# A change to a kernel

A Trainium2 kernel in Tile for eight cores. Each change is traced through the code before it is run; then its result is given, and at the end why.

## The inputs

From the reference program:

~~~python
D_MODEL = 1024
BATCH = 1
SEQ = 1024
DEPTH = 1
GRID_W = 64
D_MIX = D_MODEL
GDN_WIDTH = D_MIX // 2
NA_WIDTH = D_MIX - GDN_WIDTH
GDN_HEAD_DIM = 128
GDN_HEADS = GDN_WIDTH // GDN_HEAD_DIM
NA_HEAD_DIM = 64
NA_HEADS = NA_WIDTH // NA_HEAD_DIM
CONV_WIDTH = 5
GDN_CHUNK = 64
GDN_CONV_CH = 3 * GDN_WIDTH
NA_WIN_R = 8
NA_WIN_C = 16
NA_QBLK_C = 16
NA_KSPAN_C = NA_QBLK_C + NA_WIN_C
D_FF = 4 * D_MODEL
DEEPNORM_ALPHA = (2 * DEPTH) ** 0.25
DEEPNORM_BETA = (8 * DEPTH) ** -0.25
LN_EPS = 1e-5
RMS_EPS = 1e-6
SPLIT_POINTS = (3 * GDN_WIDTH, 4 * GDN_WIDTH, 4 * GDN_WIDTH + 2 * GDN_HEADS, 4 * GDN_WIDTH + 4 * GDN_HEADS)
D_IN = 4 * GDN_WIDTH + 4 * GDN_HEADS + 3 * NA_WIDTH
kernel_name = "hybrid_gdn_natten_deepnorm_encoder"
_first_inputs = setup_float32
_narrow_inputs = setup_float32
~~~

The reference program's inputs, by name, type and shape, before any split over the cores:

~~~text
x: bfloat16 [1, 1024, 1024]
ln_in_g: bfloat16 [1024]
ln_in_b: bfloat16 [1024]
w_in: bfloat16 [1, 1024, 3600]
conv_w: bfloat16 [1, 5, 1536]
a_log: bfloat16 [1, 2, 4]
dt_bias: bfloat16 [1, 2, 4]
gdn_norm_g: bfloat16 [1, 128]
rpb: bfloat16 [1, 8, 15, 31]
na_norm_g: bfloat16 [1, 64]
w_out: bfloat16 [1, 1024, 1024]
ln1_g: bfloat16 [1, 1024]
ln1_b: bfloat16 [1, 1024]
w1: bfloat16 [1, 1024, 4096]
b1: bfloat16 [1, 4096]
w2: bfloat16 [1, 4096, 1024]
b2: bfloat16 [1, 1024]
ln2_g: bfloat16 [1, 1024]
ln2_b: bfloat16 [1, 1024]
~~~

## The kernel

This version passes the check below. Parts that the changes do not touch are left out, as marked.

~~~python
import math
from contextlib import ExitStack
import ml_dtypes
import numpy as np
import concourse.bass as bass
from concourse import mybir
from concourse import replica_groups as rgp
F32 = mybir.dt.float32
BF = mybir.dt.bfloat16
ACT = mybir.ActivationFunctionType
ALU = mybir.AluOpType
AX = mybir.AxisListType
# ... lines 13 to 15 left out
NT = 8
# ... lines 17 to 25 left out
def _na_valid(own_reversed):
# ... lines 27 to 30 left out
    c0 = np.clip(c - 8, 0, 48)
# ... lines 32 to 46 left out
def _consts():
    i = np.arange(128)
    eye = np.eye(128)
    perm = np.stack([eye, eye[::-1]])
    lv = np.zeros((128, 7, 128))
    for n in range(7):
        b = 1 << n
        s, c = i[:, None], i[None, :]
        lv[:, n, :] = -1.0 * ((s // (2 * b) == c // (2 * b)) & ((s // b) % 2 == 0) & ((c // b) % 2 == 1))
# ... lines 56 to 63 left out
    cb = np.concatenate([eye, np.ones((128, 128)), tri, sl, neg, eye[::-1], nw, np.full((128, 128), 1.0 / 128),
                         lv.reshape(128, 896)], axis=1)
    cf = np.concatenate([tri, sl, np.ones((128, 128)), eye[::-1]], axis=1)
# ... lines 67 to 72 left out
def kernel(tc, ins, outs):
    with ExitStack() as st:
        _body(tc, ins, outs, st)
def _body(tc, ins, outs, st):
# ... lines 77 to 85 left out
    NCB = cb.shape[1]
    ET = mybir.EngineType
    pre0 = act.preload_act_table_set("natural_log_exp_and_others")
# ... lines 89 to 91 left out
    def pl(name, side, bufs=1, stack=None, **kw):
        return (stack or st).enter_context(tc.tile_pool(name=name, bufs=bufs, side=side, **kw))
    ps = st.enter_context(tc.tile_pool(name="ps", bufs=1, space=PSUM))
    P1 = pl("persist", "left")
    WB = pl("wbuf", "left", bufs=3)
    projst, mixst, lnst = ExitStack(), ExitStack(), ExitStack()
    EA = pl("early", "left", stack=projst)
    MB = pl("mixb", "right", stack=mixst)
    LN = pl("lnin", "right", stack=lnst)
    TAGS = {"A": 2, "G": 4, "N": 1, "O": 1}
    def bank(name, dt=F32, tag="A"):
        return ps.tile([128, 512 if dt == F32 else 1024], dt, name=name, tag=tag, bufs=TAGS[tag])
    def v3(ap, c=128):
        return ap.rearrange("p (a c) -> p a c", c=c)
# ... lines 106 to 109 left out
    x = ins["x"][0]
    w_in = ins["w_in"][0]
    cbt = P1.tile([128, NCB], BF, name="cbt")
    eye, ones_b, tri_b, sl_b, neg, flip = [cbt[:, 128 * i:128 * i + 128] for i in range(6)]
    nwt = cbt[:, 768:1024]
    mean_b = cbt[:, 1024:1152]
    lvm = cbt[:, 1152:2048]
    cft = P1.tile([128, 512], F32, name="cft")
    tri, sl, ones_f, flip_f = [cft[:, 128 * i:128 * i + 128] for i in range(4)]
    pm = P1.tile([128, 128], BF, name="pm")
    rowsA = P1.tile([16, 128], BF, name="rowsA")
    rowsC = P1.tile([15, 128], BF, name="rowsC")
    rows = P1.tile([NROW, 128], BF, name="rows")
    perm_rows = P1.tile([15, 15], BF, name="perm_rows")
    al2 = P1.tile([128, 16], BF, name="al2")
    WQ, WK, WV, WNQ, WNK, WNV, WAB = [128 * i for i in range(7)]
    wraw = EA.tile([128, 8, 784], BF, name="wraw")
    spq = [None]
    in_manual = [False]
    def after(ins, other):
        tc.add_manual_dep(ins.ins, other.ins.name, mybir.DependencyInfo(mybir.DependencyClass.Sync, mybir.DependencyReason.DATA), reason="order of loads")
    def spd(out, in_):
        if spq[0] is None or in_manual[0]:
            spq[0] = sp.dma_start(out=out, in_=in_)
        else:
            with tc.issue_after(spq[0].ins):
                spq[0] = sp.dma_start(out=out, in_=in_)
# ... lines 137 to 143 stand in the diff
    bmask = EA.tile([128, 3, 384], BF, name="bmask")
    strip = nc.dram_tensor("rp_strip", [2 * RL1], BF)
    dj = nc.dram_tensor("rp_cols", [2, 3, 16, 19, 32], BF)
    Zt = [[MB.tile([128, 4, 128], BF, name=f"Z{n}_{h}") for h in range(2)] for n in range(1, 7)]
    wlt = [[MB.tile([128, 4, 128], BF, name=f"wl{n}_{h}") for h in range(2)] for n in range(1, 7)]
    eye4 = eye.unsqueeze(1).to_broadcast([128, 4, 128])
    def const(name, v):
        t = P1.tile([128, 1], F32, name=name)
# ... lines 152 to 155 left out
    def early_loads():
        act.dma_start(out=cbt[:, 0:1152], in_=h_cb[:, 0:1152])
        act.dma_start(out=rowsA[0:8, :], in_=ins["ln_in_g"].rearrange("(k p) -> k p", p=128))
        act.dma_start(out=rowsA[8:16, :], in_=ins["ln_in_b"].rearrange("(k p) -> k p", p=128))
        act.dma_start(out=al2[:, 0:8], in_=ins["a_log"].rearrange("a b c -> (a b c)").partition_broadcast(128))
        act.dma_start(out=al2[:, 8:16], in_=ins["dt_bias"].rearrange("a b c -> (a b c)").partition_broadcast(128))
# ... lines 162 to 173 left out
        spd(cbt[:, 1152:NCB], h_cb[:, 1152:NCB])
# ... lines 175 to 178 left out
        spd(wz[:], w_in[:, 1536:2048].rearrange("(k p) f -> p k f", p=128))
    def vec_dmas():
        for s in (1, 2, 0):
            pool.dma_start(out=rowsC[5 * s:5 * s + 5, :], in_=ins["conv_w"][0, :, bass.ds(hd * 128 + s * 512, 128)])
        pool.dma_start(out=perm_rows[:], in_=h_rp[bass.ds(dr, 1)].rearrange("a p f -> (a p) f"))
        src = ins["rpb"].rearrange("l h r c -> l h (r c)")[0, bass.ds(hd * 2, 2), :]
        pool.dma_start(out=v3(rps[:], RL1)[:, 0:2, PAD:PAD + 465], in_=src.unsqueeze(0))
        pool.dma_start(out=rows[0:1, :], in_=ins["gdn_norm_g"][:, :])
    def vec_dmas2():
        pool.dma_start(out=rows[1:33, :], in_=ins["b1"][0].rearrange("(k p) -> k p", p=128))
        pool.dma_start(out=rows[33:34, 0:64], in_=ins["na_norm_g"][:, :])
        pool.dma_start(out=rows[33:34, 64:128], in_=ins["na_norm_g"][:, :])
        pool.dma_start(out=rows[34:42, :], in_=ins["ln1_g"][0].rearrange("(k p) -> k p", p=128))
        pool.dma_start(out=rows[42:50, :], in_=ins["ln1_b"][0].rearrange("(k p) -> k p", p=128))
    def flip_rpb():
        r4 = v3(rps[:], RL1)
# ... lines 195 to 202 left out
    def bias_dmas():
        dj0 = dj[:]
        for h in range(2):
            for ti in range(3):
                bias_last.append(spd(bias[:, h * 3 + ti, :], bass.AP(dj0.tensor, (h * 3 + ti) * 16 * 608, [[32, 8], [608, 16], [1, 384]])))
# ... lines 208 to 217 left out
    cols = P1.tile([128, 65], F32, name="cols")
    colsb = P1.tile([128, 15], BF, name="colsb")
    cols1a = P1.tile([128, 16], F32, name="cols1a")
    dg = EA.tile([128, 15, 128], BF, name="dg")
    def taps():
        pcols = bank("pcols", tag="N")
        pe.matmul(pcols[:, 0:15], lhsT=rowsC[:], rhs=perm_rows[:], start=True, stop=True)
        dve.tensor_copy(out=colsb[:], in_=pcols[:, 0:15])
        for s in (1, 2, 0):
            pool.tensor_tensor(out=dg[:, 5 * s:5 * s + 5, :], in0=eye.unsqueeze(1).to_broadcast([128, 5, 128]),
                               in1=colsb[:, 5 * s:5 * s + 5].unsqueeze(2).to_broadcast([128, 5, 128]), op=ALU.mult)
    def other_cols():
        pcols = bank("pcols2", tag="N")
        pe.matmul(pcols[:, 0:NROW], lhsT=rows[:], rhs=eye[0:NROW, 0:NROW], start=True, stop=True)
        dve.tensor_copy(out=cols[:, 15:65], in_=pcols[:, 0:NROW])
        dve.tensor_scalar(out=cols1a[:], in0=cols[:, 49:65], scalar1=ALPHA, scalar2=None, op0=ALU.mult)
    colsA = P1.tile([128, 16], F32, name="colsA")
    xT = EA.tile([128, 8, 768], BF, name="xT")
    mvs, rss, pts = {}, {}, {}
    def ln_stats(i):
# ... lines 238 to 249 left out
        act.activation(out=rs[:], in_=mv[:, 1:2], func=ACT.Ln, bias=epsln[:])
        act.activation(out=rs[:], in_=rs[:], func=ACT.Exp, scale=-0.5)
        mvs[i], rss[i] = mv, rs
    def ln_stats_act(i):
        mv = LN.tile([128, 2], F32, name=f"mv{i}")
        rs = LN.tile([128, 1], F32, name=f"rs{i}")
        jk = LN.tile([128, D], BF, name="jk", tag="jk", bufs=1)
        act.activation(out=jk[:], in_=xt[i][:], func=ACT.Copy, scale=-1.0 / D, accum_out=mv[:, 0:1])
        act.activation(out=jk[:], in_=xt[i][:], func=ACT.Square, bias=mv[:, 0:1], accum_out=mv[:, 1:2])
        act.activation(out=rs[:], in_=mv[:, 1:2], func=ACT.Ln, scale=1.0 / D, bias=epsln[:])
        act.activation(out=rs[:], in_=rs[:], func=ACT.Exp, scale=-0.5)
# ... lines 261 to 269 stand in the diff
        w = 512 if gp == 0 else 256
        per = 2 if gp == 0 else 4
        for k in range(8):
            o = (k % per) * w + a * 128
            pe.transpose(pts[gp][k // per][:, o:o + 128], xn[:, k * 128:(k + 1) * 128], pm[:])
    def ln_evac(gp, k, on_act):
# ... lines 276 to 279 left out
        if on_act:
            act.activation(out=o, in_=src, func=ACT.Identity, scale=colsA[:, k:k + 1], bias=colsA[:, 8 + k:9 + k])
        else:
            dve.tensor_scalar(out=o, in0=src, scalar1=colsA[:, k:k + 1], scalar2=colsA[:, 8 + k:9 + k], op0=ALU.mult, op1=ALU.add)
    def proj(off, lo, n, tag="A"):
        p = bank("pj", tag=tag)
# ... lines 286 to 288 left out
    hx = [EA.tile([128, 516], BF, name=f"hx{s}") for s in range(3)]
# ... lines 290 to 292 left out
    abx = P1.tile([128, 4, 16], F32, name="abx")
    ext = P1.tile([128, 4, 16], F32, name="ext")
    gbt = P1.tile([128, 4, 16], F32, name="gbt")
    nea = P1.tile([128, 8], F32, name="nea")
    gbo = P1.tile([128, 2, 4], F32, name="gbo")
    absel = P1.tile([128, 4, 2], F32, name="absel")
    absnd = P1.tile([128, 4, 2], F32, name="absnd")
    abrcv = P1.tile([128, 4, 2], F32, name="abrcv")
    SEC = (WQ, WK, WV)
    def ab_prep():
        act.activation(out=nea[:], in_=al2[:, 0:8], func=ACT.Exp)
    def ab_proj():
        p = bank("pab", tag="O")
# ... lines 306 to 308 left out
        pab = v3(p[:, 0:64], 16)
        dve.tensor_tensor(out=abx[:, :, 0:8], in0=pab[:, :, 0:8], in1=al2[:, 8:16].unsqueeze(1).to_broadcast([128, 4, 8]), op=ALU.add)
        dve.tensor_scalar(out=ext[:, :, 8:16], in0=pab[:, :, 8:16], scalar1=-1.0, scalar2=80.0, op0=ALU.mult, op1=ALU.min)
        dve.scalar_tensor_tensor(out=ext[:, :, 0:8], in0=abx[:, :, 0:8], scalar=-1.0, in1=abx[:, :, 0:8], op0=ALU.mult, op1=ALU.min)
    def ab_act():
        act.activation(out=ext[:], in_=ext[:], func=ACT.Exp)
        act.activation(out=abx[:, :, 8:16], in_=ext[:, :, 0:8], func=ACT.Ln, bias=1.0)
    def ab_fin():
# ... lines 317 to 319 left out
        dve.scalar_tensor_tensor(out=gbt[:, :, 0:8], in0=gbt[:, :, 0:8], scalar=-1.0, in1=nea[:].unsqueeze(1).to_broadcast([128, 4, 8]), op0=ALU.mult, op1=ALU.mult)
# ... lines 321 to 323 left out
        for e in range(2):
            dve.tensor_copy(out=gbo[:, e, :], in_=gbt[:, :, bass.ds(pid + 8 * e, 1)].rearrange("p a b -> p (a b)"))
    def ab_flip():
        p = bank("pabf", tag="O")
        pe.matmul(p[:, 0:8], lhsT=flip_f, rhs=absel[:].rearrange("p a b -> p (a b)"), start=True, stop=True)
        dve.tensor_copy(out=absnd[:], in_=v3(p[:, 0:8], 2)[:, ::-1, :])
    def section_proj(s):
        p = proj(SEC[s], 0, 512, tag="G")
        if s == 1:
            dve.tensor_copy(out=hx[s][:, 2:514], in_=p[:])
        else:
            act.copy(out=hx[s][:, 2:514], in_=p[:])
    xh2 = EA.tile([128, 8, 2], BF, name="xh2")
    def halo_x():
        for m in range(2):
            o = xh2[:, 4 * m:4 * m + 4, :]
            g_, b_ = [colsA[:, c + 4 * m:c + 4 * m + 4].unsqueeze(2).to_broadcast([128, 4, 2]) for c in (0, 8)]
            t = EA.tile([128, 4, 2], F32, name=f"xh2f{m}")
            dve.tensor_tensor(out=t[:], in0=v3(pts[1][m][:], 256)[:, :, 0:2], in1=g_, op=ALU.mult)
            dve.tensor_tensor(out=o, in0=t[:], in1=b_, op=ALU.add)
    def halos():
        p = bank("phalo", tag="N")
# ... lines 346 to 351 left out
    def section_conv(s):
        p = bank("pconv", tag="G")
        for tap in range(5):
            pe.matmul(p[:], lhsT=dg[:, 5 * s + tap, :], rhs=hx[s][:, tap:tap + 512], start=(tap == 0), stop=(tap == 4))
        act.activation(out=own[s][:], in_=p[:], func=ACT.Silu)
        silu[s] = dve.tensor_copy(out=snd[s][:], in_=own[s][:, ::-1])
    GBL = {}
    def sm(name, n=4, dt=F32):
        return P1.tile([128, n], dt, name=name)
    bet, exs, ngc, Es, egs = {}, {}, {}, {}, {}
    gtm = [[MB.tile([128, 4, 128], BF, name=f"gt{h}{m}", tag=f"gt{m}", bufs=1) for m in range(2)] for h in range(2)]
    def gates0(h, g, beta):
        ghb, glo = sm(f"ghb{h}", 4, BF), sm(f"glo{h}")
        first = dve.tensor_copy(out=ghb[:], in_=g)
        dve.tensor_tensor(out=glo[:], in0=g, in1=ghb[:], op=ALU.subtract)
# ... lines 367 to 373 stand in the diff
        bet[h] = beta
        return first
    def gates1(h, g):
        pgc = bank("pgc", tag="O")
        pe.matmul(pgc[:, 0:4], lhsT=tri, rhs=g, start=True, stop=True)
        pe.matmul(pgc[:, 4:8], lhsT=sl, rhs=g, start=True, stop=True)
        pe.matmul(pgc[:, 8:12], lhsT=ones_f, rhs=g, start=True, stop=True)
        ex, negc = sm(f"ex{h}", 12), sm(f"negc{h}")
        E_, eg = MB.tile([128, 4, 128], BF, name=f"E{h}"), MB.tile([128, 4, 128], BF, name=f"eg{h}")
        gh, gl = v2(gtm[h][0][:]), v2(gtm[h][1][:])
        p = bank("pdt", tag="G")
        pe.matmul(p[:], lhsT=sl_b, rhs=gh, start=True, stop=False)
        pe.matmul(p[:], lhsT=sl_b, rhs=gl, start=False, stop=False)
        pe.matmul(v3(p[:]), lhsT=eye, rhs=neg.unsqueeze(1).to_broadcast([128, 4, 128]), start=False, stop=True)
        act.activation(out=ex[:], in_=pgc[:, 0:12], func=ACT.Exp)
        act.activation(out=v2(E_[:]), in_=p[:], func=ACT.Exp)
        p = bank("pgb", tag="G")
        pe.matmul(p[:], lhsT=ones_b, rhs=gh, start=True, stop=False)
        pe.matmul(p[:], lhsT=ones_b, rhs=gl, start=False, stop=True)
        last = act.activation(out=v2(eg[:]), in_=p[:], func=ACT.Exp)
        dve.tensor_scalar(out=negc[:], in0=ex[:, 0:4], scalar1=-1.0, scalar2=None, op0=ALU.mult)
        exs[h], ngc[h], Es[h], egs[h] = ex, negc, E_, eg
        return last
    OWN = P1.tile([128, 8, 128], BF, name="OWN")
    xaT = P1.tile([128, 8, 128], BF, name="xaT")
    zs = P1.tile([128, 512], BF, name="zs")
# ... lines 400 to 411 stand in the diff
        return own[s][:] if h == 0 else rcv[s][:]
    ss = P1.tile([128, 16], F32, name="ss")
    bp, kds, rinv = sm("bp", 8), sm("kds", 8), sm("rinv", 8)
    rk = sm("rk", 8)
    sqs = {}
    def sumsq_a(s, h):
        sq = sqs[s, h] = MB.tile([128, 512], BF, name="sq", tag="sq", bufs=2)
        dve.tensor_tensor(out=sq[:], in0=hs_(s, h), in1=hs_(s, h), op=ALU.mult)
    def sumsq_b(s, h, col):
        sq = sqs[s, h]
        p = bank("pss", tag="N")
        for i in range(4):
            pe.matmul(p[:, i:i + 1], lhsT=sq[:, i * 128:(i + 1) * 128], rhs=ones_b[:, 0:1], start=True, stop=True)
        dve.tensor_scalar(out=ss[:, col:col + 4], in0=p[:, 0:4], scalar1=RMS_EPS if s == 1 else 0.0, scalar2=None, op0=ALU.add)
    def sumsq(s, h, col):
        sumsq_a(s, h)
        sumsq_b(s, h, col)
# ... lines 429 to 435 stand in the diff
        p = pkk[h] = bank("pkk", tag="G")
        for i in range(4):
            pe.matmul(p[:, i * 128:(i + 1) * 128], lhsT=ch(1, 4 * h + i), rhs=ch(1, 4 * h + i), start=True, stop=True)
    vT = MB.tile([128, 12, 64], BF, name="vT")
    def na_v():
        p = proj(WNV, 0, 512, tag="G")
        act.copy(out=v2(vT[:, 0:8, :]), in_=p[:])
# ... lines 443 to 448 left out
    if True:
# ... lines 450 to 456 left out
        pcolA = bank("pcolA", tag="A")
        pe.matmul(pcolA[:, 0:16], lhsT=rowsA[:], rhs=eye[0:16, 0:16], start=True, stop=True)
        dummy = bank("dummy", tag="O")
        def warm(n):
            for _ in range(n):
                pe.matmul(dummy[:], lhsT=eye, rhs=cbt[:, 0:512], start=True, stop=True)
        warm(8)
# ... lines 464 to 466 left out
        ln_apply(0)
        warm(2)
        ln_stats_act(2)
        ln_stats(3)
        ln_apply(1)
        warm(3)
        ln_stats(4)
        ln_apply(2)
        ln_apply(3)
        flip_rpb()
        taps()
        warm(1)
# ... lines 479 to 489 left out
        act.preload_act_table_set("silu_and_others")
        ln_apply(4)
        halo_x()
        ab_fin()
        section_proj(0)
        ab_flip()
# ... lines 496 to 512 stand in the diff
        return rgp.CoreAddress.from_physical(dst), rgp.get_dma_mask_from_physical(src, dst)
    with tc.collective(replica_groups=GROUPS, shared_outs=[abrcv[:]] + [r_[:] for r_ in rcv], sems=4, stream="pair", alternate_barrier_sems=True) as cc:
        cnt = None
        for arm in tc.SwitchCoreId([ET.Pool], n=128):
# ... lines 517 to 520 left out
            cc.remote_dma(abrcv[:], absnd[:], remote_sem=cc.sems[3], **kw)
            for s in (1, 2, 0):
                cc.remote_dma(rcv[s][:], snd[s][:], remote_sem=cc.sems[s], **kw)
        cc.wait_inc(cc.sems[3], cnt, acquire=[abrcv[:]])
        for s in (1, 2, 0):
            cc.wait_inc(cc.sems[s], cnt, acquire=[rcv[s][:]])
    rcvd = P1.tile([128, 1], BF, name="rcvd")
    wout = P1.tile([128, 8, 1024], BF, name="wout")
    w1v = ins["w1"][0].rearrange("(k p) f -> p k f", p=128)
    w2v = ins["w2"][0].rearrange("(k p) f -> p k f", p=128)
    w1c, w2c = [], []
    def load_w(P, which, c):
        if which == 1:
            t = P.tile([128, 8, 512], BF, name=f"w1c{c}", tag="wc")
            spd(t[:], w1v[:, :, c * 512:(c + 1) * 512])
            w1c.append(t)
        else:
            t = P.tile([128, 4, 1024], BF, name=f"w2c{c}", tag="wc")
            spd(t[:], w2v[:, 4 * c:4 * c + 4, :])
            w2c.append(t)
    lnst.close()
    GB = pl("gdn", "right", stack=mixst, reuse_waits="tile")
    def t1k(name, **kw):
        return GB.tile([128, 4, 128], BF, name=name, **kw)
    def lev(n):
        return lvm[:, n * 128:(n + 1) * 128].unsqueeze(1).to_broadcast([128, 4, 128])
    def pp(ap, n):
        return ap.rearrange("p (i m b) -> p i m b", i=4, b=1 << n)
# ... lines 549 to 551 left out
    kd = [t1k(f"kd{h}") for h in range(2)]
    pq = [t1k(f"pq{h}") for h in range(2)]
    qd = [t1k(f"qd{h}") for h in range(2)]
    igl = [t1k(f"igl{h}") for h in range(2)]
    MT = [t1k(f"MT{h}") for h in range(2)]
    QP = [t1k(f"QP{h}") for h in range(2)]
    r = [GB.tile([128, 4, 256], BF, name=f"r{h}") for h in range(2)]
    uw = [GB.tile([128, 4, 256], BF, name=f"uw{h}") for h in range(2)]
    def start_wt(h):
        p = pkk[h]
        for i in range(4):
            dve.scalar_tensor_tensor(out=wt[h][:, i, :], in0=p[:, i * 128:(i + 1) * 128], scalar=bp[:, 4 * h + i:4 * h + i + 1],
                                     in1=Es[h][:, i, :], op0=ALU.mult, op1=ALU.mult)
        dve.tensor_tensor(out=XT[h][:], in0=wt[h][:], in1=lev(0), op=ALU.mult)
        dve.tensor_tensor(out=XT[h][:], in0=XT[h][:], in1=eye4, op=ALU.add)
        for n in range(1, 7):
            e = dve if n in (1, 2) else pool
            e.tensor_tensor(out=part(wlt[n - 1][h][:], n, 1), in0=part(wt[h][:], n, 1), in1=part(lev(n), n, 1), op=ALU.mult)
    def start_x(h):
        p = bank("pxt", BF, tag="G")
        for i in range(4):
            pe.transpose(p[:, i * 128:(i + 1) * 128], XT[h][:, i, :], eye)
        act.copy(out=X[h][:], in_=v3(p[:, 0:512]))
    def lz(n, h):
        Z = Zt[n - 1][h]
        p = bank("pZ", tag="G")
        pe.matmul(pp(p[:, 0:256], n), lhsT=eye, rhs=part(eye4, n, 0), start=True, stop=False)
        for i in range(4):
            pe.matmul(p[:, i * 64:(i + 1) * 64].rearrange("p (m b) -> p m b", b=1 << n), lhsT=wlt[n - 1][h][:, i, :], rhs=part(X[h][:], n, 0)[:, i], start=False, stop=(i == 3))
        act.copy(out=part(Z[:], n, 0), in_=pp(p[:, 0:256], n))
    def lx(n, h):
        Z = Zt[n - 1][h]
        if n < 6:
            px = bank("pX", tag="G")
# ... lines 586 to 588 left out
        p = bank("pXT", tag="G")
        for i in range(4):
            pe.matmul(p[:, i * 64:(i + 1) * 64].rearrange("p (m b) -> p m b", b=1 << n), lhsT=Z[:, i, :], rhs=part(XT[h][:], n, 1)[:, i], start=True, stop=True)
        act.copy(out=part(XT[h][:], n, 1), in_=pp(p[:, 0:256], n))
    def keys(h):
        c4 = slice(4 * h, 4 * h + 4)
        dve.tensor_tensor(out=kds[:, c4], in0=bp[:, c4], in1=exs[h][:, 4:8], op=ALU.mult)
        act.activation(out=rk[:, c4], in_=ss[:, c4], func=ACT.Ln)
        act.activation(out=rinv[:, c4], in_=rk[:, c4], func=ACT.Exp, scale=0.5)
        p = bank("pkt", BF)
        p2 = bank("pvt", BF)
        for i in range(4):
            pe.transpose(p[:, i * 128:(i + 1) * 128], ch(1, 4 * h + i), eye)
        for i in range(4):
            pe.transpose(p2[:, i * 128:(i + 1) * 128], ch(2, 4 * h + i), eye)
        dve.tensor_tensor(out=r[h][:, :, 128:256], in0=v3(p[:, 0:512]), in1=bc(ngc[h][:]), op=ALU.mult)
        for i in range(4):
            act.activation(out=r[h][:, i, 0:128], in_=p2[:, i * 128:(i + 1) * 128], func=ACT.Copy, scale=rinv[:, 4 * h + i:4 * h + i + 1])
        dve.tensor_tensor(out=kd[h][:], in0=v3(p[:, 0:512]), in1=bc(kds[:, c4]), op=ALU.mult)
    def queries(h):
        p = bank("pkq", tag="G")
        for i in range(4):
            pe.matmul(p[:, i * 128:(i + 1) * 128], lhsT=ch(1, 4 * h + i), rhs=ch(0, 4 * h + i), start=True, stop=True)
        for i in range(4):
            dve.scalar_tensor_tensor(out=pq[h][:, i, :], in0=p[:, i * 128:(i + 1) * 128], scalar=bp[:, 4 * h + i:4 * h + i + 1],
                                     in1=Es[h][:, i, :], op0=ALU.mult, op1=ALU.mult)
        pool.tensor_tensor(out=v2(qd[h][:]), in0=hs_(0, h), in1=v2(egs[h][:]), op=ALU.mult)
        pool.tensor_tensor(out=igl[h][:], in0=eye4, in1=bc(exs[h][:, 8:12]), op=ALU.mult)
    def fin_uw(h):
        for i2 in range(2):
            p = bank("puw", tag="G")
            for a in range(2):
# ... lines 621 to 630 stand in the diff
            pe.matmul(p[:, i * 128:(i + 1) * 128], lhsT=uw[h][:, i, 128:256], rhs=kd[h][:, i, :], start=True, stop=True)
        dve.tensor_tensor(out=MT[h][:], in0=v3(p[:]), in1=igl[h][:], op=ALU.add)
        p = bank("pQ", tag="G")
        for i in range(4):
            pe.matmul(p[:, i * 128:(i + 1) * 128], lhsT=uw[h][:, i, 128:256], rhs=pq[h][:, i, :], start=True, stop=True)
        dve.tensor_tensor(out=QP[h][:], in0=v3(p[:]), in1=qd[h][:], op=ALU.add)
    SGW = 132
    sg = GB.tile([128, 8, SGW], BF, name="sg")
    nas = GB.tile([128, 8, 128], BF, name="nas")
# ... lines 640 to 665 stand in the diff
    vx = MB.tile([128, 12, 256], BF, name="vx")
    ona = GB.tile([128, 512], BF, name="ona")
    onav = v3(ona[:], 64)
    def na_bias():
        for h in range(2):
            for ti in range(3):
                pool.tensor_tensor(out=bias[:, 3 * h + ti, :], in0=bias[:, 3 * h + ti, :], in1=bmask[:, ti, :], op=ALU.add)
    def na_k():
        p = proj(WNK, 0, 512, tag="G")
        act.copy(out=v2(nk[:, 0:8, :]), in_=p[:])
    def na_q():
        p = proj(WNQ, 0, 512)
        act.activation(out=nq[:].rearrange("p j (r c) -> p r j c", c=16), in_=p[:].rearrange("p (r j c) -> p r j c", j=4, c=16), func=ACT.Copy, scale=0.125)
    def na_k2():
        p = proj(WNK, 512, 256)
        act.copy(out=v2(nk[:, 8:12, :]), in_=p[:, 0:256])
    def na_v2():
        p = proj(WNV, 512, 256)
        act.copy(out=v2(vT[:, 8:12, :]), in_=p[:, 0:256])
# ... lines 685 to 688 left out
    def na_vx():
        pool.memset(vx[:, :, 64:192], 1.0)
        for b0, nb in ((0, 8), (8, 4)):
            p = bank("pvx", BF)
            for b in range(nb):
                pe.transpose(p[:, b * 128:(b + 1) * 128], vblk[:, (b0 + b) // 4, (b0 + b) % 4, :], eye)
            pv = v3(p[:, 0:nb * 128])
            cp = act.copy
            cp(out=vx[:, b0:b0 + nb, 0:64], in_=pv[:, :, 0:64])
            cp(out=vx[:, b0:b0 + nb, 192:256], in_=pv[:, :, 64:128])
    po_ = {}
    prs, prts = {}, {}
    def na_sc(s):
        h, j = s // 4, s % 4
        hp = slice(64 * h, 64 * h + 64)
        p = bank("psc", tag="A")
        ti = (0, 1, 1, 2)[j]
        pe.matmul(p[:, 0:384], lhsT=flip, rhs=bias[:, h * 3 + ti, :], start=True, stop=False)
        pe.matmul(p[:, 0:384], lhsT=nq[hp, j, :], rhs=nk[hp, :, SPANS[j]:SPANS[j] + 32], start=False, stop=True)
        nm = GB.tile([128, 1], F32, name="nm", tag="nm", bufs=4)
        dve.tensor_reduce(out=nm[:], in_=p[:, 0:384], axis=AX.X, op=ALU.max, negate=True)
        pr = prs[s] = GB.tile([128, 384], BF, name="pr", tag="pr", bufs=2)
        act.activation(out=pr[:], in_=p[:, 0:384], func=ACT.Exp, bias=nm[:])
    def na_tr(s):
        pr = prs[s]
        pt = bank("ppt", BF, tag="N")
        for b in range(3):
            pe.transpose(pt[:, b * 128:(b + 1) * 128], pr[:, b * 128:(b + 1) * 128], eye)
        prt = prts[s] = GB.tile([128, 384], BF, name="prt", tag="prt", bufs=4)
        dve.tensor_copy(out=prt[:], in_=pt[:, 0:384])
    def na_pv(s):
        h, j = s // 4, s % 4
        if j == 0:
            po_[h] = bank("pno", tag="O")
        po, prt = po_[h], prts[s]
        for b in range(3):
            pe.matmul(po[:, j * 128:(j + 1) * 128], lhsT=vx[:, b * 4 + j, 128 * h:128 * h + 128], rhs=prt[:, b * 128:(b + 1) * 128], start=(b == 0), stop=(b == 2))
    def na_step(s):
        if s < 8:
            na_sc(s)
        if 0 <= s - 1 < 8:
# ... lines 730 to 766 stand in the diff
        lx(1, 0)
        na_q()
        lz(1, 1)
        sumsq_a(0, 0)
        na_v2()
        lx(1, 1)
        na_vblk()
        lz(2, 0)
        na_k2()
        sumsq_b(0, 0, 8)
        lz(2, 1)
        lx(2, 0)
        keys(0)
        lx(2, 1)
        sumsq_a(0, 1)
# ... lines 782 to 787 stand in the diff
    WB2 = pl("wbuf2", "left", bufs=5, reuse_waits="tile")
    if True:
        for c in range(3, 8):
            load_w(WB2, 1, c)
        lz(3, 1)
# ... lines 793 to 795 left out
        lz(4, 0)
        queries(0)
        na_step(0)
        lz(4, 1)
# ... lines 800 to 802 left out
        lz(5, 0)
        queries(1)
        na_step(2)
        lz(5, 1)
        lx(5, 0)
        na_step(3)
        lx(5, 1)
        lz(6, 0)
# ... lines 811 to 837 stand in the diff
        with tc.collective(replica_groups=GROUPS, shared_outs=[dst[:]], sems=1) as cc:
            (recv,) = cc.sems
            inc = cc.remote_dma_broadcast_einops(dst[:], src[:], remote_sem=recv, rearrange="R P S F -> S P R F")
            cc.wait_inc(recv, inc, acquire=[dst[:]])
    rna = P1.tile([128, 8, 128], BF, name="rna")
    rg = P1.tile([128, 8, SGW], BF, name="rg")
# ... lines 844 to 851 stand in the diff
    LB = pl("late", "right", reuse_waits="tile")
    WB3 = pl("wbuf3", "right", bufs=5, reuse_waits="tile")
    g2b = LB.tile([128, D], BF, name="g2b")
    b2b = LB.tile([128, D], BF, name="b2b")
# ... lines 856 to 868 stand in the diff
    for i in range(4):
        dve.tensor_scalar(out=dgs[:, i, :], in0=eye, scalar1=ssc[:, i:i + 1], scalar2=None, op0=ALU.mult)
# ... lines 871 to 877 stand in the diff
    orn = LB.tile([128, 512], F32, name="orn")
# ... lines 879 to 887 stand in the diff
            pe.matmul(pm1[hf][:, kk * 128:(kk + 1) * 128], lhsT=xaT[:, 4 * hf + kk, :], rhs=eye, start=(kk == 0), stop=False)
    for hf in range(2):
        for m in range(4):
            pe.matmul(pm1[hf][:], lhsT=og[:, m * 128:(m + 1) * 128], rhs=wout[:, m, hf * 512:(hf + 1) * 512], start=False, stop=False)
    for hf in range(2):
        for m in range(4):
            pe.matmul(pm1[hf][:], lhsT=ont[:, m, :], rhs=wout[:, 4 + m, hf * 512:(hf + 1) * 512], start=False, stop=(m == 3))
    def norm_stats(banks, nm):
        bs = LB.tile([128, 2, 6], F32, name=f"bs{nm}")
        mv = LB.tile([128, 2], F32, name=f"mv{nm}")
        rs = LB.tile([128, 1], F32, name=f"rs{nm}")
        for hf in range(2):
            dve.bn_stats(out=bs[:, hf, :], in_=banks[hf][:])
        dve.bn_aggr(out=mv[:], in_=bs[:])
        act.activation(out=rs[:], in_=mv[:, 1:2], func=ACT.Ln, bias=epsln[:])
# ... lines 903 to 908 stand in the diff
    dve.tensor_scalar(out=xh[:, 0:512], in0=pm1[0][:], scalar1=mv1[:, 0:1], scalar2=rs1[:], op0=ALU.subtract, op1=ALU.mult)
    act.activation(out=xh[:, 512:1024], in_=pm1[1][:], func=ACT.Identity, scale=rs1[:], bias=nmr[:])
    x1T = LB.tile([128, 8, 128], BF, name="x1T")
    x1a = LB.tile([128, 8, 128], BF, name="x1a")
    px = [bank("px1", BF), bank("px2", BF)]
    for k in (0, 4, 1, 5, 2, 6, 3, 7):
        pe.transpose(px[k // 4][:, (k % 4) * 128:(k % 4) * 128 + 128], xh[:, k * 128:(k + 1) * 128], pm[:])
    for k in (0, 4, 1, 5, 2, 6, 3, 7):
        src = px[k // 4][:, (k % 4) * 128:(k % 4) * 128 + 128]
        if k >= 4:
            act.activation(out=x1T[:, k, :], in_=src, func=ACT.Identity, scale=cols[:, 49 + k:50 + k], bias=cols[:, 57 + k:58 + k])
        else:
            dve.tensor_scalar(out=x1T[:, k, :], in0=src, scalar1=cols[:, 49 + k:50 + k], scalar2=cols[:, 57 + k:58 + k], op0=ALU.mult, op1=ALU.add)
    dve.tensor_scalar(out=x1a[:], in0=x1T[:], scalar1=ALPHA, scalar2=None, op0=ALU.mult)
    hT = LB.tile([128, 32, 128], BF, name="hT")
    for c in range(8):
        p = bank("pf1", tag="G")
        rl = LB.tile([128, 512], F32, name="rl", tag="rl", bufs=3)
# ... lines 927 to 929 left out
        for f in range(4):
            fs = slice(f * 128, (f + 1) * 128)
            act.activation(out=rl[:, fs], in_=p[:, fs], func=ACT.Relu, bias=cols[:, 16 + 4 * c + f:17 + 4 * c + f])
        dve.tensor_tensor(out=hT[:, 4 * c:4 * c + 4, :].rearrange("p a c -> p (a c)"), in0=rl[:], in1=rl[:], op=ALU.mult)
    pm2 = [bank("pm2a", tag="O"), bank("pm2b", tag="N")]
    for hf in range(2):
        pe.matmul(pm2[hf][:], lhsT=ones_b[0:1, :], rhs=b2r[0:1, hf * 512:(hf + 1) * 512], start=True, stop=False)
        for kk in range(4):
            pe.matmul(pm2[hf][:, kk * 128:(kk + 1) * 128], lhsT=x1a[:, 4 * hf + kk, :], rhs=eye, start=False, stop=False)
# ... lines 939 to 944 left out
    for hf in range(2):
        hs = slice(hf * 512, (hf + 1) * 512)
        dve.scalar_tensor_tensor(out=yt[:, hs], in0=pm2[hf][:], scalar=mv2[:, 0:1], in1=g2b[:, hs], op0=ALU.subtract, op1=ALU.mult)
        dve.scalar_tensor_tensor(out=fin[:, hs], in0=yt[:, hs], scalar=rs2[:], in1=b2b[:, hs], op0=ALU.mult, op1=ALU.add)
    al = LB.tile([128, 8, D], BF, name="al")
    with tc.collective(replica_groups=GROUPS, shared_outs=[al[:]], sems=2, stream="gather", alternate_barrier_sems=True) as cc:
        cnts = {}
        for arm in tc.SwitchCoreId([ET.Pool], n=128):
# ... lines 953 to 955 left out
            for hf in range(2):
                hs = slice(hf * 512, (hf + 1) * 512)
                cc.remote_dma(al[:, me, hs], fin[:, hs], remote_sem=cc.sems[hf], pid=to.pnc, routing_id=to.rid, dma_engine_mask=mask)
        with tc.If(pid == 0):
            for hf in range(2):
                hs = slice(hf * 512, (hf + 1) * 512)
# ... lines 962 to 964 left out
~~~

## The check

Each version is built for the chip and then run in the instruction-level simulator with its race detector on. The run must end, and the outputs must be finite and agree with the reference within bounds. A version can fail by a data race, a semaphore race, a deadlock, NaN or inf, wrong values, a read of memory that it has not written, or a refusal by the build. The simulator fills memory that was never written with NaN and refuses most reads of bytes that still belong to an earlier tile. Tile gives a tile its slot at its first write; tiles of one tag take their slots in the order in which the code first writes them, while other ready work may be reordered; a deadlock over slots is found when the kernel is built.

## Change 1, to the kernel above

~~~diff
--- before.py
+++ after.py
@@ -137,7 +137,7 @@
         return spq[0]
     def wcol(dst, off, width=128):
         spd(wraw[:, :, dst:dst + width], w_in[:, bass.ds(off, width)].rearrange("(k p) f -> p k f", p=128))
-    wz = P1.tile([128, 8, 512], BF, name="wz")
+    wz = EA.tile([128, 8, 512], BF, name="wz")
     xt = [LN.tile([128, D], BF, name=f"xt{i}") for i in range(6)]
     rps = LN.tile([1, 4 * RL1], BF, name="rps")
     bias = MB.tile([128, 6, 384], BF, name="bias")
@@ -261,9 +261,16 @@
         mvs[i], rss[i] = mv, rs
         negated.add(i)
     negated = set()
-    def ln_apply(i):
+    def ln_apply_a(i):
         xn = LN.tile([128, D], BF, name="xn", tag="xn", bufs=4)
         dve.tensor_scalar(out=xn[:], in0=xt[i][:], scalar1=mvs[i][:, 0:1], scalar2=rss[i][:], op0=ALU.add if i in negated else ALU.subtract, op1=ALU.mult)
+        xns[i] = xn
+    xns = {}
+    def ln_apply(i):
+        ln_apply_a(i)
+        ln_apply_t(i)
+    def ln_apply_t(i):
+        xn = xns[i]
         gp, a = i // 4, i % 4
         if a == 0:
             pts[gp] = [bank(f"pt{gp}{m}", BF, tag=tg) for m, tg in enumerate("GGGG" if gp == 0 else "AA")]
@@ -367,7 +374,7 @@
         for i in range(4):
             dve.tensor_scalar(out=gtm[h][0][:, i, :], in0=tri_b, scalar1=g[:, i:i + 1], scalar2=None, op0=ALU.mult)
         for i in range(4):
-            if i < 2:
+            if h == 1 and i < 2:
                 act.activation(out=gtm[h][1][:, i, :], in_=tri_b, func=ACT.Copy, scale=glo[:, i:i + 1])
             else:
                 dve.tensor_scalar(out=gtm[h][1][:, i, :], in0=tri_b, scalar1=glo[:, i:i + 1], scalar2=None, op0=ALU.mult)
@@ -400,12 +407,22 @@
     def own_tokens():
         own_tile = nc.s_assert_within(hd + dr * (3 - hd * 2), 0, 3)
         pool.tensor_copy(out=OWN[:], in_=xT[:].rearrange("p k (a c) -> p k a c", c=128)[:, :, bass.ds(own_tile, 1), :].rearrange("p k a c -> p k (a c)"))
-    def gate():
-        pz = bank("pz", tag="O")
+    zc = P1.tile([128, 512], F32, name="zc")
+    ze = P1.tile([128, 512], F32, name="ze")
+    def gate_mm():
+        pz = bank("pz", tag="G")
         for e in range(4):
             for k in range(8):
                 pe.matmul(pz[:, e * 128:(e + 1) * 128], lhsT=wz[:, k, e * 128:(e + 1) * 128], rhs=OWN[:, k, :], start=(k == 0), stop=(k == 7))
-        return act.activation(out=zs[:], in_=pz[:], func=ACT.Silu)
+        act.copy(out=zc[:], in_=pz[:])
+        pool.tensor_scalar(out=ze[:], in0=zc[:], scalar1=-80.0, scalar2=None, op0=ALU.max)
+    def gate_act(m):
+        if m == 0:
+            act.activation(out=ze[:], in_=ze[:], func=ACT.Exp, scale=-1.0)
+        elif m == 1:
+            act.activation(out=ze[:], in_=ze[:], func=ACT.Ln, bias=1.0)
+        else:
+            act.activation(out=ze[:], in_=ze[:], func=ACT.Exp, scale=-1.0)
     def ch(s, n):
         return own[s][:, n * 128:(n + 1) * 128] if n < 4 else rcv[s][:, (n - 4) * 128:(n - 3) * 128]
     def hs_(s, h):
@@ -429,7 +446,6 @@
     pkk = {}
     def start_a(h):
         c4 = slice(4 * h, 4 * h + 4)
-        sumsq(1, h, 4 * h)
         dve.reciprocal(out=bp[:, c4], in_=ss[:, c4])
         dve.tensor_tensor(out=bp[:, c4], in0=bp[:, c4], in1=bet[h], op=ALU.mult)
     def start_kk(h):
@@ -496,17 +512,18 @@
         halos()
         ln_stats(5)
         section_conv(1)
+        gates0(0, gbo[:, 0, :], gbo[:, 1, :])
         section_conv(2)
+        ln_apply_a(5)
+        sumsq_a(1, 0)
         section_conv(0)
-        ln_apply(5)
-        gates0(0, gbo[:, 0, :], gbo[:, 1, :])
+        ln_apply_t(5)
         dj_dmas()
         bias_dmas()
         pre2 = act.preload_act_table_set("natural_log_exp_and_others")
         gates1(0, gbo[:, 0, :])
-        start_a(0)
+        sumsq_b(1, 0, 0)
         start_kk(0)
-        na_v()
     def peer_of(arm, rank):
         src = rgp.logical_to_physical_core_id(arm.logical)
         dst = rgp.logical_to_physical_core_id(arm.logical - arm.logical % 8 + rank)
@@ -621,10 +638,7 @@
                 i = 2 * i2 + a
                 pe.matmul(p[:, a * 256:(a + 1) * 256], lhsT=XT[h][:, i, :], rhs=r[h][:, i, :], start=True, stop=True)
             o = uw[h][:, 2 * i2:2 * i2 + 2, :]
-            if i2 == 0:
-                dve.tensor_copy(out=o, in_=v3(p[:], 256))
-            else:
-                act.copy(out=o, in_=v3(p[:], 256))
+            act.copy(out=o, in_=v3(p[:], 256))
     def fin_mq(h):
         p = bank("pM", tag="G")
         for i in range(4):
@@ -640,26 +654,27 @@
     def slot(n):
         return bass.ds(dr * (7 - 2 * n) + n, 1)
     scan = {"S": None}
-    def scan_half(h):
-        pS, pO = [bank("pSa", tag="G"), bank("pSb", tag="G")], [bank("poa", tag="G"), bank("pob", tag="G")]
-        for i in range(4):
-            n = 4 * h + i
-            c = slice((i // 2) * 128, (i // 2) * 128 + 128)
-            pSn, pon = pS[i % 2], pO[i % 2]
-            S = scan["S"]
-            if n < NT - 1:
-                pe.matmul(pSn[:, c], lhsT=kd[h][:, i, :], rhs=uw[h][:, i, 0:128], start=True, stop=(n == 0))
-                if n > 0:
-                    pe.matmul(pSn[:, c], lhsT=MT[h][:, i, :], rhs=S[:], start=False, stop=True)
-            pe.matmul(pon[:, c], lhsT=uw[h][:, i, 0:128], rhs=pq[h][:, i, :], start=True, stop=(n == 0))
+    def scan_chunk(n):
+        h, i = n // 4, n % 4
+        if i == 0:
+            scan["b"] = [bank("pSa", tag="G"), bank("pSb", tag="G")], [bank("poa", tag="G"), bank("pob", tag="G")]
+        pS, pO = scan["b"]
+        c = slice((i // 2) * 128, (i // 2) * 128 + 128)
+        pSn, pon = pS[i % 2], pO[i % 2]
+        S = scan["S"]
+        if n < NT - 1:
+            pe.matmul(pSn[:, c], lhsT=kd[h][:, i, :], rhs=uw[h][:, i, 0:128], start=True, stop=(n == 0))
             if n > 0:
-                pe.matmul(pon[:, c], lhsT=S[:], rhs=QP[h][:, i, :], start=False, stop=True)
-            if n < NT - 1:
-                S = GB.tile([128, 128], BF, name="S", tag="S", bufs=3)
-                act.copy(out=S[:], in_=pSn[:, c])
-                scan["S"] = S
-            o = sg[:, slot(n), 0:128].rearrange("p a c -> p (a c)")
-            dve.tensor_copy(out=o if n < 4 else o[:, ::-1], in_=pon[:, c])
+                pe.matmul(pSn[:, c], lhsT=MT[h][:, i, :], rhs=S[:], start=False, stop=True)
+        pe.matmul(pon[:, c], lhsT=uw[h][:, i, 0:128], rhs=pq[h][:, i, :], start=True, stop=(n == 0))
+        if n > 0:
+            pe.matmul(pon[:, c], lhsT=S[:], rhs=QP[h][:, i, :], start=False, stop=True)
+        if n < NT - 1:
+            S = GB.tile([128, 128], BF, name="S", tag="S", bufs=3)
+            act.copy(out=S[:], in_=pSn[:, c])
+            scan["S"] = S
+        o = sg[:, slot(n), 0:128].rearrange("p a c -> p (a c)")
+        dve.tensor_copy(out=o if n < 4 else o[:, ::-1], in_=pon[:, c])
     nq = MB.tile([128, 4, 128], BF, name="nq")
     nk = MB.tile([128, 12, 64], BF, name="nk")
     vblk = MB.tile([128, 3, 4, 128], BF, name="vblk")
@@ -730,37 +745,50 @@
             na_tr(s - 1)
         for d in {2: (0,), 3: (1,), 4: (2,), 5: (3,), 8: (4, 5), 9: (6,), 10: (7,)}.get(s, ()):
             na_pv(d)
-    def na_norm(h):
-        hp = slice(64 * h, 64 * h + 64)
+    lnn = {}
+    def na_norm_a(h, c0, c1):
         po = po_[h]
         sqn = GB.tile([128, 512], BF, name="sqn", tag="sqn", bufs=1)
-        act.activation(out=sqn[:], in_=po[:], func=ACT.Square)
+        act.activation(out=sqn[:, c0:c1], in_=po[:, c0:c1], func=ACT.Square)
         pn = bank("pns", tag="N")
-        pe.matmul(pn[:], lhsT=nwt[:, 128 * h:128 * h + 128], rhs=sqn[:], start=True, stop=True)
-        ln_ = GB.tile([128, 512], F32, name="ln_", tag="ln_", bufs=1)
-        act.activation(out=ln_[hp, :], in_=pn[hp, :], func=ACT.Ln)
-        act.activation(out=ln_[hp, :], in_=ln_[hp, :], func=ACT.Exp, scale=-0.5)
-        for j in range(4):
-            js = slice(j * 128, (j + 1) * 128)
-            dve.scalar_tensor_tensor(out=onav[hp, :, 16 * j:16 * j + 16], in0=v3(po[hp, js], 16),
-                                     scalar=cols[hp, 48:49], in1=v3(ln_[hp, js], 16), op0=ALU.mult, op1=ALU.mult)
+        pe.matmul(pn[:, c0:c1], lhsT=nwt[:, 128 * h:128 * h + 128], rhs=sqn[:, c0:c1], start=True, stop=True)
+        lnn[h, c0] = pn
+    def na_norm_b(h, c0, c1):
+        hp = slice(64 * h, 64 * h + 64)
+        pn = lnn[h, c0]
+        if c0 == 0:
+            lnn[h] = GB.tile([128, 512], F32, name="ln_", tag="ln_", bufs=1)
+        ln_ = lnn[h]
+        act.activation(out=ln_[hp, c0:c1], in_=pn[hp, c0:c1], func=ACT.Ln)
+        act.activation(out=ln_[hp, c0:c1], in_=ln_[hp, c0:c1], func=ACT.Exp, scale=-0.5)
+    def na_norm_c(h):
+        hp = slice(64 * h, 64 * h + 64)
+        pv, lv = [t[hp, :].rearrange("p (j r c) -> p r j c", j=4, c=16) for t in (po_[h], lnn[h])]
+        for r_ in range(8):
+            o = nas[hp, slot(r_ // 2), 64 * (r_ % 2):64 * (r_ % 2) + 64].rearrange("p a (j c) -> p (a j) c", j=4)
+            dve.scalar_tensor_tensor(out=o, in0=pv[:, r_], scalar=cols[hp, 48:49], in1=lv[:, r_], op0=ALU.mult, op1=ALU.mult)
     gb1 = [abrcv[:, :, e:e + 1].rearrange("p a b -> p (a b)") for e in range(2)]
     if True:
         gates0(1, gb1[0], gb1[1])
+        sumsq_a(1, 1)
+        start_a(0)
         gates1(1, gb1[0])
+        sumsq_b(1, 1, 4)
+        start_kk(1)
+        na_v()
         start_wt(0)
+        start_x(0)
         start_a(1)
-        start_x(0)
-        start_kk(1)
+        start_wt(1)
+        start_x(1)
+        gate_mm()
         arrived = dve.tensor_copy(out=rcvd[:], in_=rcv[0][:, 0:1])
         spd(wout[:], ins["w_out"][0].rearrange("(k p) f -> p k f", p=128))
         after(spq[0], arrived)
         for c in range(3):
             load_w(WB, 1, c)
+        lz(1, 0)
         na_k()
-        start_wt(1)
-        lz(1, 0)
-        start_x(1)
         for k in range(4):
             ln_evac(1, k, False)
             ln_evac(1, 4 + k, True)
@@ -782,6 +810,10 @@
         lz(3, 0)
         na_vx()
         sumsq_b(0, 1, 12)
+        pool.memset(sg[:, :, 128:SGW], 0.0)
+        pool.memset(nas[:], 0.0)
+        for n in range(NT):
+            pool.tensor_copy(out=sg[:, slot(n), 128:129].rearrange("p a c -> p (a c)"), in_=ss[:, 8 + n:9 + n])
         other_cols()
         na_bias()
     projst.close()
@@ -811,27 +843,34 @@
         na_step(4)
         lz(6, 1)
         lx(6, 0)
+        fin_uw(0)
         na_step(5)
         lx(6, 1)
-        fin_uw(0)
-        na_norm(0)
+        fin_mq(0)
+        fin_uw(1)
         na_step(6)
-        fin_uw(1)
-        fin_mq(0)
+        na_norm_a(0, 0, 512)
+        gate_act(0)
+        scan_chunk(0)
+        fin_mq(1)
+        scan_chunk(1)
         na_step(7)
-        fin_mq(1)
-        pool.memset(sg[:, :, 128:SGW], 0.0)
-        pool.memset(nas[:], 0.0)
-        for n in range(NT):
-            pool.tensor_copy(out=sg[:, slot(n), 128:129].rearrange("p a c -> p (a c)"), in_=ss[:, 8 + n:9 + n])
-        scan_half(0)
+        scan_chunk(2)
+        na_norm_b(0, 0, 512)
+        scan_chunk(3)
+        na_norm_c(0)
+        scan_chunk(4)
         na_step(8)
+        scan_chunk(5)
         na_step(9)
+        scan_chunk(6)
         na_step(10)
-        scan_half(1)
-        na_norm(1)
-        for n in range(4):
-            pool.tensor_copy(out=nas[:, slot(n), :].rearrange("p a c -> p (a c)"), in_=ona[:, n * 128:(n + 1) * 128])
+        scan_chunk(7)
+        na_norm_a(1, 0, 512)
+        na_norm_b(1, 0, 512)
+        na_norm_c(1)
+        gate_act(1)
+        gate_act(2)
     reg.close()
     in_manual[0] = False
     def a2a(dst, src):
@@ -844,8 +883,7 @@
     a2a(rg, sg)
     a2a(rna, nas)
     dve.tensor_scalar(out=xaT[:], in0=OWN[:], scalar1=ALPHA, scalar2=None, op0=ALU.mult)
-    with tc.issue_after(gate().ins):
-        act.preload_act_table_set("natural_log_exp_and_others")
+    dve.scalar_tensor_tensor(out=zs[:], in0=zc[:], scalar=cols[:, 15:16], in1=ze[:], op0=ALU.mult, op1=ALU.mult)
     ont = P1.tile([128, 4, 128], BF, name="ont")
     got = dve.tensor_copy(out=ont[:], in_=rna[:, bass.ds(dr * 4, 4), :])
     mixst.close()
@@ -856,13 +894,18 @@
     b2r = LB.tile([1, D], BF, name="b2r")
     for c in range(5):
         load_w(WB3, 2, c)
-        if c == 1:
+        if c == 0:
             after(spq[0], got)
     spd(g2b[:], ins["ln2_g"][0].partition_broadcast(128))
     spd(b2b[:], ins["ln2_b"][0].partition_broadcast(128))
     spd(b2r[:], ins["b2"][:, :])
     for c in range(5, 8):
         load_w(WB, 2, c)
+    def warm_after(n, ins):
+        with tc.issue_after(ins.ins):
+            d = bank("warm", tag="A")
+            for _ in range(n):
+                pe.matmul(d[:], lhsT=eye, rhs=cbt[:, 0:512], start=True, stop=True)
     dgs = LB.tile([128, 4, 128], BF, name="dgs")
     ssc = LB.tile([128, 4], F32, name="ssc")
     dve.tensor_scalar(out=ssc[:], in0=rg[:, 0:4, 128:129].rearrange("p a c -> p (a c)"), scalar1=128.0 * RMS_EPS, scalar2=None, op0=ALU.mult)
@@ -871,7 +914,7 @@
     osum = LB.tile([128, 4, 128], F32, name="osum")
     dve.tensor_tensor(out=osum[:], in0=rg[:, 0:4, 0:128], in1=rg[:, 4:8, 0:128], op=ALU.add)
     osq = LB.tile([128, 512], BF, name="osq")
-    act.activation(out=osq[:], in_=osum[:].rearrange("p a c -> p (a c)"), func=ACT.Square)
+    osq_i = act.activation(out=osq[:], in_=osum[:].rearrange("p a c -> p (a c)"), func=ACT.Square)
     p = bank("pos")
     pe.matmul(p[:], lhsT=ones_b, rhs=dgs[:].rearrange("p a c -> p (a c)"), start=True, stop=False)
     pe.matmul(p[:], lhsT=mean_b, rhs=osq[:], start=False, stop=True)
@@ -879,9 +922,10 @@
     act.activation(out=orn[:], in_=p[:], func=ACT.Ln, bias=epso[:])
     act.activation(out=orn[:], in_=orn[:], func=ACT.Exp, scale=-0.5)
     ozg = LB.tile([128, 512], F32, name="ozg")
-    dve.scalar_tensor_tensor(out=ozg[:], in0=osum[:].rearrange("p a c -> p (a c)"), scalar=cols[:, 15:16], in1=zs[:], op0=ALU.mult, op1=ALU.mult)
+    dve.tensor_tensor(out=ozg[:], in0=osum[:].rearrange("p a c -> p (a c)"), in1=zs[:], op=ALU.mult)
     og = LB.tile([128, 512], BF, name="og")
     dve.tensor_tensor(out=og[:], in0=ozg[:], in1=orn[:], op=ALU.mult)
+    warm_after(10, osq_i)
     pm1 = [bank("pm1a", tag="O"), bank("pm1b", tag="N")]
     for hf in range(2):
         for kk in range(4):
@@ -903,6 +947,7 @@
         act.activation(out=rs[:], in_=rs[:], func=ACT.Exp, scale=-0.5)
         return mv, rs
     mv1, rs1 = norm_stats(pm1, "1")
+    warm_after(12, got)
     xh = LB.tile([128, D], BF, name="xh")
     nmr = LB.tile([128, 1], F32, name="nmr")
     dve.tensor_scalar(out=nmr[:], in0=mv1[:, 0:1], scalar1=rs1[:], scalar2=-1.0, op0=ALU.mult, op1=ALU.mult)
~~~

### Trace

1. Hunks in order.
- `wz` moves from `P1` to `EA`. `ln_apply` splits into `_a` (DVE, `xn`) and `_t` (PE transposes).
- `gates0`: for h=0 all eight scalings go to DVE.
- `gate` becomes `gate_mm` (tag G; `zc`, `ze`) plus three `gate_act` steps. `start_a` loses `sumsq`.
- First block: `gates0(0)` and `sumsq_a(1, 0)` come earlier; `start_a(0)` and `na_v` move to the second block.
- `fin_uw`: both copies on ACT. `scan_half` becomes `scan_chunk(n)`.
- `na_norm` splits into a/b/c, and c writes `nas` directly.
- Memsets of `sg` and `nas` come earlier, and the late steps are reordered.
- `zs` is now a DVE product; the `after` moves to c==0; `warm_after` (tag A) is added twice.

2. `wz` in `EA`: is it still live when read? `early_loads` writes it by `spd(wz[:], ...)`. Its only reader, `gate_mm()`, is traced before `projst.close()`, and `WB2` opens with `reuse_waits="tile"`. Space: visible `EA` is 12544+12288+2304+3840+3096+96 = 34168 bytes, now 42360. `P1` loses 8192 and gains 4096. Later, `WB2` needs 40960 with a smaller `P1`, so that phase shrinks. The early phase grows 4096; its full total cannot be formed.

3. Is `OWN` written before `gate_mm`? The call of `own_tokens` is left out. It reads `xT`, which lives in `EA`, and must precede `gate_mm()`, which reads `OWN` and stands before `projst.close()`. The second block up to that close is printed and does not hold it, which puts it in the first block.

4. Gate arithmetic. `ze = max(z,-80)`; Exp of -ze is at most e^80 = 5.5e34, finite in fp32. Ln with bias 1, then Exp of the negative, gives sigmoid(z). `zs = zc * cols[:,15:16] * ze` is silu(z) times the norm gain, and `ozg` drops that gain. `cols[:, 15:65]` comes from `other_cols()`, earlier in the trace. Pool touches only `zc` and `ze`, both SBUF. Values agree.

5. `sumsq` moved: `ss[:, 0:4]` is written by `sumsq_b(1, 0, 0)` before `start_a(0)`, and `ss[:, 4:8]` by `sumsq_b(1, 1, 4)` before `start_a(1)`. `sumsq_a(1, 0)` reads `own[1]`, written by `section_conv(1)`; `sumsq_a(1, 1)` reads `rcv[1]` after its `wait_inc`. Tag `sq` has two slots, read in order. `bet[0]` is set by `gates0(0)`, whose `gbo` comes from `ab_fin()`. Nothing is read early.

6. G slots in the second block: `pkk[0]`, `pdt`, `pgb`, `pkk[1]` are four. The fifth, `na_v`'s, takes a freed one: `pdt` is read by an ACT Exp earlier in the text. `start_wt(0)` needs only `start_a(0)`, `Es[0]` and `pkk[0]`. `pxt`, `pxt`, `pz`, `pZ` follow with their readers in place. No cycle.

7. `scan_chunk`. n=0: first writes of `pSa` and `poa`. `fin_mq(1)` then uses two slots and frees them. n=1: `pSb`, `pob`. n=4: new banks, after n=2 and n=3 have copied theirs out. n=7 skips pS. Chunks 0 and 2 share a bank, but their accumulation groups do not overlap in time. `MT[1]` and `QP[1]` are complete before n=4.

8. `na_norm_c` indices. Old: `ona[r*64+16j+c]` from `po[j*128+r*16+c]`, then copied by 128 to slot n. New: r goes to `slot(r//2)` offset `64*(r%2)`, j step 16. r=0 gives slot 0 offset 0; r=5 gives slot 2 offset 64; r=7 gives slot 3 offset 64. Same map, one PSUM input, all operands starting at partition 64h. The `nas` memset on Pool is traced first.

9. Tag N, `TAGS["N"] = 1`. Traced order near the end: `na_step(6)` writes `ppt` for s=5, `na_norm_a(0)` writes `pns`, then `na_step(7)` runs `na_tr(6)`, whose `bank("ppt", BF, tag="N")` needs the same slot. Who frees `pns`? Only `act.activation(out=ln_[hp, c0:c1], in_=pn[hp, c0:c1], func=ACT.Ln)` in `na_norm_b(0, 0, 512)`, which stands after `na_step(7)` and `scan_chunk(2)`. Before this change `na_norm(0)` read its bank out before `na_step(6)`.

10. Does that close a loop? In text order, PE: `pns` matmul, chunks 0 and 1, scores of 7, transposes of 6, chunk 2. ACT: Square, gate Exp, S copies of 0 and 1, Exp of 7, S copy of 2, then the Ln. The transposes wait for the Ln; the Ln sits behind `act.copy(out=S[:], in_=pSn[:, c])` of chunk 2; that copy waits for chunk 2's matmuls, which sit behind the transposes on PE. The Trainium skill calls the ScalarE queue strict FIFO and has MATMULs start in program order, so this loop cannot resolve itself if the text order is kept.

11. Can a scheduler move chunk 2, or the Ln, ahead? Neither depends on `na_tr(6)`: the Ln needs only `pns`, and chunk 2 needs S and G banks. Free reordering would break the loop. But this stretch ends with `reg.close()` and `in_manual[0] = False`, and `spd` drops its ordering edge while `in_manual[0]` is set, which fits a region whose order is the text's. The lines that open it are left out. The old stretch is consistent with strict text order in every tag; here only N breaks it.

12. Tag O: `po_[1]` is first written in `na_step(8)`, after `na_norm_c(0)` has read `po_[0]`. The second norm runs a, b, c without a break. `pr` has two slots: that of 7 follows `na_tr(5)`. These hold in text order.

13. Tail. `warm_after` banks take tag A between `pos` and `px1`/`px2` and have no reader; two slots suffice. The `issue_after` edge binds instructions on its instruction's engine, ACT or DVE here, so the PE matmuls get none, which is harmless. The `after` at c==0 makes a load wait for `got`, which depends only on the `rna` exchange. The dropped table preload followed the Silu that is gone.

14. Weighing: data flow, indices and arithmetic hold. The one fault found is the N bank held by `pns` across `na_tr(6)`, with its reader queued behind work that follows that transpose. If the manual stretch keeps text order the loop is certain; with free reordering it vanishes and the version passes. The printed signs lean towards kept order, so the forecast is a deadlock over the slot found at build, with real doubt.

Verdict before the run: it deadlocks (chance of passing: 42 in 100).

### Result

The version deadlocked.

~~~text
concourse.bass_interp.DeadlockException: Deadlock detected!
Tile ppt_1911 (needed by I-1912, InstMatmult from kernel.py::731) is waiting for a slot of tag 'N' of pool 'ps' (bufs=1); all of that tag's slots are held by pns_1873.
If the tiles on a line above must be live at the same time, raise bufs= for their tag or give some of them another tag.
Core 0, ins I-1913, InstMatmult from kernel.py::731 deadlocked waiting for instruction I-1912, InstMatmult from kernel.py::731 to start in instruction I-1913
Core 0, ins I-1914, InstMatmult from kernel.py::731 deadlocked waiting for instruction I-1912, InstMatmult from kernel.py::731 to start in instruction I-1914
Core 0, ins I-1916, InstTensorCopy from kernel.py::733 deadlocked waiting for instruction I-1914, InstMatmult from kernel.py::731 to complete in instruction I-1916
Core 0, ins I-1916, InstTensorCopy from kernel.py::733 deadlocked waiting for instruction I-1913, InstMatmult from kernel.py::731 to complete in instruction I-1916
Core 0, ins I-1917, InstMatmult from kernel.py::666 deadlocked waiting for instruction I-1914, InstMatmult from kernel.py::731 to start in instruction I-1917
Core 0, ins I-1918, InstMatmult from kernel.py::668 deadlocked waiting for instruction I-1917, InstMatmult from kernel.py::666 to start in instruction I-1918
Core 0, ins I-1919, InstMatmult from kernel.py::669 deadlocked waiting for instruction I-1918, InstMatmult from kernel.py::668 to start in instruction I-1919
Core 0, ins I-1920, InstMatmult from kernel.py::671 deadlocked waiting for instruction I-1919, InstMatmult fro
~~~

## Trying a fix

Steps 9 and 10 found this fault. `pns_1873` is the bank of `na_norm_a(0, 0, 512)`, `ppt_1911` that of `na_tr(6)` in `na_step(7)`, and chunk 2 is stuck behind it on PE. A repair must put the Ln of `na_norm_b` before `na_step(7)`; the message is cut.

~~~diff
--- before.py
+++ after.py
@@ -855,7 +855,7 @@
         fin_mq(1)
         scan_chunk(1)
+        na_norm_b(0, 0, 512)
         na_step(7)
         scan_chunk(2)
-        na_norm_b(0, 0, 512)
         scan_chunk(3)
         na_norm_c(0)
~~~

The Ln now follows only the S copies of chunks 0 and 1, whose matmuls precede `na_step(7)`, so the N bank is freed before `ppt` needs it. `ln_` and `sqn` keep one live tile each, `po_[0]` is still read before `na_step(8)`, and the G order is unchanged. No space is added. Later tags hold in text order; what remains is a hidden fault in values or races that the deadlock kept from showing. Chance of passing: 87 in 100.

The patched version was refused by the build.

~~~text
(TensorCopy: I-1952)Source Kernel "test_kernel:timed_kernel"File "kernel.py",line 677 [INTERNAL_ERROR] [NCC_IBIR158] Access pattern out of bounds on instruction 'I-1952'. Pattern: [[1056,128],[-1,128]] - Please open a support ticket at https:/issues/new. You may also be able to obtain more information using the 'XLA_IR_DEBUG' and 'XLA_HLO_DEBUG' environment variables.
~~~

### A second try, on top of the first

The first fault is gone: the message names no tile and no slot. Another now shows. The pattern [[1056,128],[-1,128]] is that of `sg`, whose row is 8 × 132 = 1056, walked backwards over 128 elements; only `o[:, ::-1]` in `scan_chunk`, for n of 4 or more, writes so. Its start is 127 above a slot offset that `dr` decides. If a register carries all of that start, the pattern taken alone reaches from 0 down to -127, outside the tensor. `scan_half` held the same expression and was accepted, so the likely trigger is the changed lowering of the DVE offsets, now that `na_norm_c` also writes at `slot` there; the message does not settle that. A repair has to keep the backward step off the register-addressed side. Reversing `pon[:, c]`, whose start is static, stores the same values.

~~~diff
--- before.py
+++ after.py
@@ -675,5 +675,5 @@
             scan["S"] = S
         o = sg[:, slot(n), 0:128].rearrange("p a c -> p (a c)")
-        dve.tensor_copy(out=o if n < 4 else o[:, ::-1], in_=pon[:, c])
+        dve.tensor_copy(out=o, in_=pon[:, c] if n < 4 else pon[:, c][:, ::-1])
     nq = MB.tile([128, 4, 128], BF, name="nq")
     nk = MB.tile([128, 12, 64], BF, name="nk")
~~~

For n of 4 or more, element j of `o` receives column 127 - j of the bank's slice, exactly what the reversed write stored, and the write has the ascending form that chunks 0 to 3 already use. The static read starts at 127 or 255 of a 512-column bank and stays inside it. No tile, wait or byte is added. The risk left is another refusal or a wrong value behind this message. Chance of passing: 82 in 100.

The patched version passed the check.

The last run confirms both patches together on the check; the patched version was not run on a chip. The first opens the loop over the slot and keeps the split, giving up only the later place of `na_norm_b`, its Ln and Exp, behind `na_step(7)` and chunk 2. The second corrects no wrong address: with `dr` 0 or 1, `slot(n)` lies in 0 to 7 and the refused write stays inside `sg` as the code states it. It avoids a form that the build refused, and stores the same values. "A repair must" is too strong: another free bank would also do. "follows only the S copies" is wrong: the Square and the gate Exp precede it too. The register and lowering account stays unproven, and with it that a repair has to keep the backward step off that side.

## Why change 1 failed

The deciding rule, that a slot is granted at first write and held until its readers finish, is Tile's, and the message applies it. That PE keeps text order here is shown by the "to start" waits; the printed part shows no such wait for ACT. Before the change, one `na_norm(0)` wrote and read `pns`, before `na_step(6)`.

The deadlock hid a refusal. The build checks that an access pattern stays inside its tensor, and it refused the backward write into `sg` through the offset of `slot(n)`. The same values pass when the static read of `pon` is reversed and the write ascends. `scan_half` held the same reversed write and passed, so a negative step at such an offset is not refused in every program. What in the changed program made the difference, the runs do not show.

On a chip. The build stops while the instructions are being ordered, so no program exists and nothing reaches a chip.

The trace in hindsight. The forecast was right. Step 9 decided it by finding `pns` held across `na_tr(6)`, and step 10 closed the loop through chunk 2. Recounted: 34168 and 42360 bytes in step 2, and the net early growth of 4096, are correct; so is the index map in step 8.

Step 11's doubt, whether chunk 2 or the Ln could be moved ahead, rested on the left-out lines that open the stretch; the message settles it for chunk 2, which waits on PE behind the transposes, and the slot still held shows that the Ln did not go ahead either. Step 3 inferred that `OWN` is written in left-out lines, which the print cannot confirm.

Step 7 weighed the banks of `scan_chunk` and not the form of its write, and step 14 counted one fault, expecting the version to pass without the loop. With the loop gone, the build refused that write. The `wz` move, the `sumsq` moves and `na_norm_c` stand unchanged in the patched version; `scan_chunk` stands with its reversal moved to the read.

To carry over. When a change splits a routine that writes and reads a PSUM tile, list every first write of the same tag between the two halves; with one slot, a request there deadlocks if the reader is ordered behind work that waits on that request. A deadlock can hide a refusal. Where the build refuses a backward step at a computed offset, reversing an operand whose start is static may store the same values.
